# A change to a kernel

A Trainium2 kernel in Tile. Each change is traced through the code before it is run; then its result is given, and at the end why.

## The reference

~~~python
import jax, jax.numpy as jnp
from jax import lax
import numpy as np
D_MODEL = 1024
BATCH = 1
SEQ = 1024
DEPTH = 2
N_MIXERS = 2
NORM_EPS = 1e-5
DILATED_GROUPS = ((128, 1), (512, 4), (2048, 16))
N_GROUPS = len(DILATED_GROUPS)
ATTN_HEADS = 8
HEAD_DIM = D_MODEL // ATTN_HEADS
ATTN_WIDTH = ATTN_HEADS * HEAD_DIM
ATTN_IN = N_GROUPS * 3 * ATTN_WIDTH
ATTN_BLOCK = 128
ROPE_THETA = 10000.0
GLA_HEADS = 4
GLA_KEY_DIM = D_MODEL // 2
GLA_VAL_DIM = D_MODEL
GLA_DK = GLA_KEY_DIM // GLA_HEADS
GLA_DV = GLA_VAL_DIM // GLA_HEADS
GLA_GATE_RANK = 16
GLA_GATE_NORMALIZER = 16.0
GLA_CHUNK = 64
GLA_IN = 2 * GLA_KEY_DIM + 2 * GLA_VAL_DIM + GLA_GATE_RANK
D_FF = 4 * D_MODEL
kernel_name = "hybrid_dilated_attn_gla_sqrelu"
def rmsnorm(x, w):
    xf = x.astype(jnp.float32)
    y = xf * lax.rsqrt(jnp.mean(xf * xf, axis=-1, keepdims=True) + NORM_EPS)
    return (y * w.astype(jnp.float32)).astype(x.dtype)
def rope_tables(seq_len, dim):
    pos = jnp.arange(seq_len, dtype=jnp.float32)
    inv_freq = ROPE_THETA ** (-jnp.arange(0, dim, 2, dtype=jnp.float32) / dim)
    ang = pos[:, None] * inv_freq[None, :]
    return jnp.cos(ang), jnp.sin(ang)
def apply_rope(t, cos, sin):
    tf = t.astype(jnp.float32)
    half = tf.shape[-1] // 2
    t1, t2 = tf[..., :half], tf[..., half:]
    c = cos[None, :, None, :]
    s = sin[None, :, None, :]
    return jnp.concatenate([t1 * c - t2 * s, t2 * c + t1 * s], axis=-1)
def dilated_group_attention(q, k, v, dil, n_back):
    B, S, H, D = q.shape
    L = S // dil
    def to_res(t):
        return t.reshape(B, L, dil, H, D).transpose(0, 2, 3, 1, 4)
    C = min(ATTN_BLOCK, L)
    nb = -(-L // C)
    Lp = nb * C
    K = n_back + C
    qr = jnp.pad(to_res(q), ((0, 0), (0, 0), (0, 0), (0, Lp - L), (0, 0)))
    qr = qr.reshape(B, dil, H, nb, C, D)
    kv_pad = ((0, 0), (0, 0), (0, 0), (n_back, Lp - L), (0, 0))
    kr = jnp.pad(to_res(k), kv_pad)
    vr = jnp.pad(to_res(v), kv_pad)
    idx = jnp.arange(nb)[:, None] * C + jnp.arange(K)[None, :]
    kb = kr[:, :, :, idx, :]
    vb = vr[:, :, :, idx, :]
    s = jnp.einsum('bzhnqd,bzhnkd->bzhnqk', qr, kb)
    qi = jnp.arange(C)[:, None]
    kj = jnp.arange(K)[None, :]
    rel = qi - kj + n_back
    key_idx = jnp.arange(nb)[:, None, None] * C + kj[None] - n_back
    mask = (rel >= 0) & (rel <= n_back) & (key_idx >= 0)
    s = jnp.where(mask, s, -jnp.inf)
    m = jnp.max(s, axis=-1, keepdims=True)
    p = jnp.exp(s - m)
    l = jnp.sum(p, axis=-1)
    o = jnp.einsum('bzhnqk,bzhnkd->bzhnqd', p, vb) / l[..., None]
    lse = m[..., 0] + jnp.log(l)
    o = o.reshape(B, dil, H, Lp, D)[:, :, :, :L]
    o = o.transpose(0, 3, 1, 2, 4).reshape(B, S, H, D)
    lse = lse.reshape(B, dil, H, Lp)[:, :, :, :L]
    lse = lse.transpose(0, 3, 1, 2).reshape(B, S, H)
    return o, lse
def dilated_attention(h, w_in, w_out):
    B, S, _ = h.shape
    qkv = (h @ w_in).reshape(B, S, N_GROUPS, 3, ATTN_HEADS, HEAD_DIM)
    cos, sin = rope_tables(S, HEAD_DIM)
    outs, lses = [], []
    for g, (window, dil) in enumerate(DILATED_GROUPS):
        q = apply_rope(qkv[:, :, g, 0], cos, sin) * (HEAD_DIM ** -0.5)
        k = apply_rope(qkv[:, :, g, 1], cos, sin)
        v = qkv[:, :, g, 2].astype(jnp.float32)
        o_g, lse_g = dilated_group_attention(q, k, v, dil, window // dil)
        outs.append(o_g)
        lses.append(lse_g)
    alpha = jax.nn.softmax(jnp.stack(lses, axis=0), axis=0)
    o = jnp.sum(alpha[..., None] * jnp.stack(outs, axis=0), axis=0)
    return o.reshape(B, S, ATTN_WIDTH).astype(h.dtype) @ w_out
def gla_mixer(h, w_in, w_gate_up, b_gate, norm_w, w_out):
    B, S, _ = h.shape
    nc = S // GLA_CHUNK
    proj = h @ w_in
    s1 = GLA_KEY_DIM
    s2 = 2 * GLA_KEY_DIM
    s3 = s2 + GLA_VAL_DIM
    s4 = s3 + GLA_VAL_DIM
    q, k, v = proj[..., :s1], proj[..., s1:s2], proj[..., s2:s3]
    g_out, gate_lr = proj[..., s3:s4], proj[..., s4:]
    gk = gate_lr @ w_gate_up + b_gate
    log_a = jax.nn.log_sigmoid(gk.astype(jnp.float32)) / GLA_GATE_NORMALIZER
    def chunked(t, d):
        t = t.astype(jnp.float32).reshape(B, nc, GLA_CHUNK, GLA_HEADS, d)
        return t.transpose(0, 3, 1, 2, 4)
    qc = chunked(q, GLA_DK) * (GLA_DK ** -0.5)
    kc = chunked(k, GLA_DK)
    vc = chunked(v, GLA_DV)
    b = jnp.cumsum(chunked(log_a, GLA_DK), axis=-2)
    b_last = b[..., -1:, :]
    q_t = qc * jnp.exp(b)
    k_t = kc * jnp.exp(-b)
    causal = jnp.tril(jnp.ones((GLA_CHUNK, GLA_CHUNK), dtype=bool))
    A = jnp.where(causal, jnp.einsum('bhncd,bhnsd->bhncs', q_t, k_t), 0.0)
    o_intra = jnp.einsum('bhncs,bhnsv->bhncv', A, vc)
    U = jnp.einsum('bhncd,bhncv->bhndv', kc * jnp.exp(b_last - b), vc)
    decay = jnp.exp(b_last[..., 0, :])
    def step(state, inp):
        u, a = inp
        return a[..., None] * state + u, state
    init = jnp.zeros((B, GLA_HEADS, GLA_DK, GLA_DV), jnp.float32)
    _, s_prev = lax.scan(step, init, (jnp.moveaxis(U, 2, 0), jnp.moveaxis(decay, 2, 0)))
    s_prev = jnp.moveaxis(s_prev, 0, 2)
    o = o_intra + jnp.einsum('bhncd,bhndv->bhncv', q_t, s_prev)
    o = o.transpose(0, 2, 3, 1, 4).reshape(B, S, GLA_HEADS, GLA_DV)
    o = rmsnorm(o, norm_w)
    gate = jax.nn.silu(g_out.astype(jnp.float32)).reshape(B, S, GLA_HEADS, GLA_DV)
    o = (o * gate).reshape(B, S, GLA_VAL_DIM).astype(h.dtype)
    return o @ w_out
def sq_relu_mlp(h, w_up, w_down):
    a = jax.nn.relu(h @ w_up)
    return (a * a) @ w_down
def setup_inputs(seed: int = 0) -> dict:
    key = jax.random.key(seed)
    ks = jax.random.split(key, 16)
    n_attn = (DEPTH + 1) // N_MIXERS
    n_gla = DEPTH // N_MIXERS
    def w(k, shape, fan_in):
        return jax.random.normal(k, shape, jnp.float32) * (fan_in ** -0.5)
    def gain(k, shape):
        return 1.0 + 0.02 * jax.random.normal(k, shape, jnp.float32)
    return {
        "x": jax.random.normal(ks[0], (BATCH, SEQ, D_MODEL), jnp.float32),
        "norm_mix_w": gain(ks[1], (DEPTH, D_MODEL)),
        "norm_mlp_w": gain(ks[2], (DEPTH, D_MODEL)),
        "final_norm_w": gain(ks[3], (D_MODEL,)),
        "attn_w_in": w(ks[4], (n_attn, D_MODEL, ATTN_IN), D_MODEL),
        "attn_w_out": w(ks[5], (n_attn, ATTN_WIDTH, D_MODEL), ATTN_WIDTH),
        "gla_w_in": w(ks[6], (n_gla, D_MODEL, GLA_IN), D_MODEL),
        "gla_w_gate_up": w(ks[7], (n_gla, GLA_GATE_RANK, GLA_KEY_DIM), GLA_GATE_RANK),
        "gla_b_gate": 0.02 * jax.random.normal(ks[8], (n_gla, GLA_KEY_DIM), jnp.float32),
        "gla_norm_w": gain(ks[9], (n_gla, GLA_DV)),
        "gla_w_out": w(ks[10], (n_gla, GLA_VAL_DIM, D_MODEL), GLA_VAL_DIM),
        "mlp_w_up": w(ks[11], (DEPTH, D_MODEL, D_FF), D_MODEL),
        "mlp_w_down": w(ks[12], (DEPTH, D_FF, D_MODEL), D_FF),
    }
def reference(x, norm_mix_w, norm_mlp_w, final_norm_w, attn_w_in, attn_w_out,
              gla_w_in, gla_w_gate_up, gla_b_gate, gla_norm_w, gla_w_out,
              mlp_w_up, mlp_w_down):
    for i in range(DEPTH):
        h = rmsnorm(x, norm_mix_w[i])
        j = i // N_MIXERS
        if i % N_MIXERS == 0:
            x = x + dilated_attention(h, attn_w_in[j], attn_w_out[j])
        else:
            x = x + gla_mixer(h, gla_w_in[j], gla_w_gate_up[j], gla_b_gate[j],
                              gla_norm_w[j], gla_w_out[j])
        h = rmsnorm(x, norm_mlp_w[i])
        x = x + sq_relu_mlp(h, mlp_w_up[i], mlp_w_down[i])
    return rmsnorm(x, final_norm_w)
_drawn_inputs = setup_inputs
def setup_inputs(seed=0):
    import zlib
    import numpy as np
    out = dict(_drawn_inputs(seed))
    spreads = {}
    factors = {'norm_mix_w': 2.924,
     'final_norm_w': 9.054,
     'gla_b_gate': 8.0,
     'gla_norm_w': 20.291,
     'norm_mlp_w': 2.728}
    for name, (base, spread) in spreads.items():
        noise = np.random.default_rng([zlib.crc32(name.encode()), seed]).standard_normal(out[name].shape)
        drawn = base * np.exp(spread * noise) if base else spread * noise
        out[name] = __import__('jax').numpy.asarray(drawn.astype(out[name].dtype))
    for name, factor in factors.items():
        out[name] = (out[name] * factor).astype(out[name].dtype)
    return out
~~~

## The kernel

This version passes the check below. Parts that the changes do not touch are left out, as marked.

~~~python
import math
from collections import deque
from contextlib import ExitStack
import concourse.bass as bass
import concourse.tile as tile
from concourse import mybir
from concourse._compat import with_exitstack
F32 = mybir.dt.float32
F32R = mybir.dt.float32r
BF16 = mybir.dt.bfloat16
U32 = mybir.dt.uint32
AF = mybir.ActivationFunctionType
OP = mybir.AluOpType
# ... lines 14 to 16 left out
P = 128
D = 1024
S = 1024
NB = S // P
KT = D // P
HEADS = 8
HD = 128
# ... lines 24 to 36 left out
def hybrid_trunk(ctx, tc, x, norm_mix, norm_mlp, norm_fin, a_in, a_out, g_in, g_up, g_b, g_nw,
                 g_out, m_up, m_down, tab, msk, gmask, ident_d, out):
    nc = tc.nc
    pe, act, dve, pool, sp = nc.tensor, nc.scalar, nc.vector, nc.gpsimd, nc.sync
    cst = ctx.enter_context(tc.tile_pool(name="cst", bufs=1))
    wk = ctx.enter_context(tc.tile_pool(name="wk", bufs=1))
    psp = ctx.enter_context(tc.tile_pool(name="psp", bufs=8, space=PSUM))
    drp = ctx.enter_context(tc.tile_pool(name="drp", bufs=1, space=DRAM))
# ... lines 45 to 47 left out
    def k4(shape, dt, name):
        return wk.tile(shape, dt, name=name, tag="k4", bufs=25)
    def t2(shape, dt, name):
        return wk.tile(shape, dt, name=name, tag="t2", bufs=8)
    def r6(shape, name):
        return wk.tile(shape, F32, name=name, tag="r6", bufs=1)
    def sm(shape, name):
        return wk.tile(shape, F32, name=name, tag="sm", bufs=19)
    def bank(name):
        return psp.tile([P, 512], F32, name=name, tag="ps", bufs=8)
# ... lines 58 to 88 left out
    class Weights:
# ... lines 90 to 100 left out
        def add(self, src):
            self.slots.append(src)
# ... lines 103 to 109 left out
        def prep(self, eng=pool):
# ... lines 111 to 125 left out
            lo = k4(list(src.shape), F32R, "wlo")
# ... lines 127 to 151 left out
    a_in, a_out, g_in, g_out = a_in[0], a_out[0], g_in[0], g_out[0]
    ident = cst.tile([P, P], F32, name="ident")
# ... lines 154 to 156 left out
        sp.dma_start(t, bass.AP(tensor=row.tensor, offset=row.offset, ap=[[0, P], [1, D]]))
        return t
    def mm3(ps, sh, sl, mh, ml, start, stop):
        pe.matmul(ps, sh, mh, start=start, stop=False)
        pe.matmul(ps, sh, ml, start=False, stop=False)
        pe.matmul(ps, sl, mh, start=False, stop=stop)
    def split(hi, lo, src, on_act=True):
# ... lines 164 to 167 left out
        dve.tensor_tensor(lo, src, hi.bitcast(F32), op=OP.subtract)
# ... lines 169 to 172 left out
        act.activation(t, ss, AF.Ln, scale=scale, bias=eps)
        dve.tensor_scalar(v, ss, scale, EPS, op0=OP.mult, op1=OP.add)
        act.activation(y, t, AF.Exp, scale=-0.5)
# ... lines 176 to 190 left out
    def norm_scale(rows, wbc, step=512, y=None):
        y = row_rstd(rows) if y is None else y
        xn = [k4([P, D], F32, "xn") for _ in rows]
        for c in range(0, D, step):
            sl = slice(c, c + step)
            for i, r in enumerate(rows):
                if wbc is None:
                    dve.tensor_scalar(xn[i][:, sl], r[:, sl], y[:, i:i + 1], None, op0=OP.mult)
                else:
                    dve.scalar_tensor_tensor(xn[i][:, sl], r[:, sl], y[:, i:i + 1], wbc[:, sl], op0=OP.mult, op1=OP.mult)
        return xn
    def transpose_pair(src, hi, lo):
        ps = bank("pT").rearrange("p (k t) -> p k t", k=2)
        for k in range(2):
            for i in range(2):
                pe.transpose(ps[:, k, 128 * i:128 * i + 128], src(k, i), ident)
        split(hi, lo, ps)
    def turn_eight(srcs):
        ps = [bank("pT") for _ in range(2)]
        for n, src in enumerate(srcs):
            for e in range(2):
                k = slice(64 * e, 64 * e + 64)
                pe.transpose(ps[e][:, 64 * n:64 * n + 64], src[k, :], ident[k, k], tile_position=(64 * e, 0))
        return ps
    class Split:
        def __init__(self, hi, lo):
            self.hi, self.lo = hi, lo
        @staticmethod
        def at(tiles, k):
            n = 4 // len(tiles)
            return tiles[k // n][:, k % n, :]
        def parts(self, k):
            return self.at(self.hi, k), self.at(self.lo, k)
    def pieces(c, *sets):
        n = max(len(s) for s in sets)
        sl = slice(256 * c, 256 * c + 256)
        for j in range(n):
            yield tuple(s[j][:, :, sl] if len(s) == n else s[0][:, 2 * j:2 * j + 2, sl] for s in sets)
    class Halves:
        def __init__(self, xs, wbc, up, spill):
            self.xs, self.wbc, self.up, self.spill = xs, wbc, up, spill
            self.xn, self.y = {}, {}
            one = lambda name, dt: [h8([P, 4, 512], dt, name)]
            self.one = one
# ... lines 235 to 238 left out
        def norm(self, p, step=512):
            self.xn[p] = norm_scale([self.xs[p][:, 0, :], self.xs[p][:, 1, :]], self.wbc, step, self.y.pop(p, None))
            if self.spill is not None:
                sp.dma_start(self.spill[256 * p:256 * p + 256, :].rearrange("(i p) d -> p i d", p=P), self.xs[p])
        def turn(self, p, pairs=(0, 2, 1, 3)):
            if p % 2 == 0 and (p // 2, 0) not in self.a:
                for k in range(2):
                    self.a[p // 2, k] = self.one("a", F32)
            xn = self.xn[p]
            if self.wbc is not None:
                for c in range(2):
# ... lines 250 to 252 left out
                    for e, ps in enumerate(turn_eight([xn[i][:, n:n + 128] for n in cols for i in range(2)])):
                        act.activation(dst[:, :, :, e, :], ps.rearrange("p (k i t) -> p k i t", k=4, i=2), AF.Copy)
                return
            for kp in pairs:
                ps = bank("pT").rearrange("p (k t) -> p k t", k=2)
                for k in range(2):
                    for i in range(2):
                        c = 256 * kp + 128 * k
                        pe.transpose(ps[:, k, 128 * i:128 * i + 128], xn[i][:, c:c + 128], ident)
# ... lines 262 to 276 stand in the diff
            ps, s = self.ps[c, kp], self.up.h[("a11", "a12")[c]]
            for k in range(2):
# ... lines 279 to 290 stand in the diff
                h[name] = Split(hi(name + "h", F32R), lo(name + "l", F32R))
            s = h[name]
            for x, t in pieces(c, src, s.hi):
                act.activation(t, x, AF.Copy)
            for x, t, r in pieces(c, src, s.hi, s.lo):
                dve.tensor_tensor(r, x, t.bitcast(F32), op=OP.subtract)
        def combine(self, c, to, x, y, op):
            for t, u, v in pieces(c, to, x, y):
                dve.tensor_tensor(t, u, v, op=op)
        def cut(self, name, c):
            a = self.a
            src = {"a11": a.get((0, 0)), "a12": a.get((0, 1)), "a22": a.get((1, 1)),
                   "s1": getattr(self, "s1", None), "s2": getattr(self, "s2", None),
                   "s3": a.get((1, 0)), "s4": a.get((0, 1))}[name]
            self.split(name, src, c, self.one, self.two if name in ("s2", "s3", "s4") else self.one)
        def sum3(self):
            a = self.a
            for c in range(2):
                self.combine(c, a[1, 0], a[0, 0], a[1, 0], OP.subtract)
        def sum4(self):
            a = self.a
            for c in range(2):
                self.combine(c, a[0, 1], a[0, 1], self.s2, OP.subtract)
        def sum1(self, c):
            if c == 0:
                self.s1, self.s2 = self.two("s1", F32), self.two("s2", F32)
            self.combine(c, self.s1, self.a[1, 0], self.a[1, 1], OP.add)
        def sum2(self, c):
            self.combine(c, self.s2, self.s1, self.a[0, 0], OP.subtract)
        def middle(self, tb):
            if tb == 3:
                self.turn(0)
            elif tb == 4:
                self.split("a11", self.a[0, 0], 0, self.one, self.one)
                self.split("a12", self.a[0, 1], 0, self.one, self.one)
            elif tb == 5:
                self.turn(1)
            elif tb == 6:
                self.split("a11", self.a[0, 0], 1, self.one, self.one)
                self.split("a12", self.a[0, 1], 1, self.one, self.one)
            elif tb == 7:
                self.turn(2)
        def after(self, tb):
            up = self.up
            if tb == 7:
                self.sum1(0)
# ... lines 337 to 346 left out
        def finish(self):
            up, a = self.up, self.a
            P1, P2, P6, P5, P7, P4, P3 = range(7)
            def split(name, src, lo):
                for c in range(2):
                    self.split(name, src, c, self.one, lo)
# ... lines 353 to 358 left out
            self.turn(3)
# ... lines 360 to 502 left out
    class Ahead:
# ... lines 504 to 509 left out
        def plan(self, p):
# ... lines 511 to 513 left out
            def load():
                r["x"] = self.raw_tiles()
                for k in range(2):
                    for c, src in self.take(p, k):
                        sp.dma_start(r["x"][k][:, :, c:c + src.shape[-1]], src)
# ... lines 519 to 525 left out
            def cut(hi, lo, src, *stored):
                act.activation(hi, src, AF.Copy)
                def rest():
                    dve.tensor_tensor(lo, src, hi.bitcast(F32), op=OP.subtract)
                    if stored:
                        put(*stored)
                self.behind.append(rest)
            def less(dst, a, b):
                dve.tensor_tensor(dst, a, b, op=OP.subtract)
            def one():
                pair("ah", "al")
                cut(o["ah"][:, 0], o["al"][:, 0], block(0, 0))
                cut(o["ah"][:, 1], o["al"][:, 1], block(1, 0), "ah", "al")
# ... lines 539 to 563 left out
    class Trickle:
# ... lines 565 to 576 left out
        def rows(self, k):
            if k < 0:
                return
            raw, scale = self.raw.pop(k), gnw[:, k % 2:k % 2 + 1]
            both = [k4([P, D], F32R, n) for n in ("whi", "wlo")]
            act.activation(both[0], raw, AF.Copy, scale=scale)
            def rest():
                dve.scalar_tensor_tensor(both[1], raw, scale, both[0].bitcast(F32), op0=OP.mult, op1=OP.subtract)
                for t, to in zip(both, wout[k]):
                    sp.dma_start(to, t.bitcast(F32))
            self.behind.append(rest)
        def plan(self, p):
            r = {}
            def load():
                t = wk.tile([P, 3, 4, DK], F32, name="traw", tag="r6", bufs=1)
                x = t2([P, 4, DK], F32, "traw1")
                r.update(b11=t[:, 0], b12=t[:, 1], b22=t[:, 2], b21=x)
                for n, (k, b) in (("b11", (0, 0)), ("b21", (1, 0)), ("b22", (1, 1)), ("b12", (0, 1))):
                    sp.dma_start(r[n], cols(g_in, 512 * b + DK * p, DK, 4 * k, 4))
            def cut(src, hi, lo, i, j):
                both = k4([P, 2, 4, DK], F32R, "tb")
                h, l = both[:, 0], both[:, 1]
                act.activation(h, r[src], AF.Copy)
                def rest():
                    dve.tensor_tensor(l, r[src], h.bitcast(F32), op=OP.subtract)
                    for t, n, k in ((h, hi, i), (l, lo, j)):
                        sp.dma_start(self.out[p][PARTS.index(n)][:, 512 * k:512 * k + 512]
                                     .rearrange("p (a b) -> p a b", a=4), t.bitcast(F32))
                self.behind.append(rest)
# ... lines 606 to 634 left out
    class Up:
# ... lines 636 to 644 left out
        def load(self, p):
            if p < NP:
                self.raw[p] = [k4([P, 4, 256], F32, "raw") for _ in range(2)]
                for k in range(2):
                    sp.dma_start(self.raw[p][k], cols(self.w, 256 * p, 256, 4 * k, 4))
# ... lines 650 to 659 left out
        def cut(self, hi, lo, src):
            act.activation(hi, src, AF.Copy)
            self.remain(lambda: dve.tensor_tensor(lo, src, hi.bitcast(F32), op=OP.subtract))
        def remain(self, fn):
            fn()
# ... lines 665 to 704 left out
        def product(self, p, s, ks=range(4)):
# ... lines 706 to 713 left out
            first = s in (0, 1, 3, 5)
# ... lines 715 to 747 left out
        def add(self, p, s):
            st = self.st[p]
            if s == 1:
                c = st["c11"] = t2([P, 512], F32, "c11")
                dve.tensor_tensor(c, st["Y"], st["e1"], op=OP.add)
            elif s == 5:
                dve.tensor_tensor(st["rb"][:, 0, :], st["Z"], st["e3"], op=OP.add)
            else:
                c = st["c12"] = t2([P, 512], F32, "c12")
                dve.tensor_tensor(c, st["V"], st["e2"], op=OP.add)
# ... lines 758 to 770 left out
        def sums(self, p):
            st = self.st.pop(p)
            c11, c12, rb = st["c11"], st["c12"], st["rb"]
            s = k4([P, 2, 512], F32, "s12")
            dve.tensor_tensor(s[:, 0, :], rb[:, 0, :], rb[:, 1, :], op=OP.add)
            dve.tensor_tensor(s[:, 1, :], s[:, 0, :], c11, op=OP.subtract)
            self.store(p, 3, s)
            u = k4([P, 2, 512], F32, "s34")
            dve.tensor_tensor(u[:, 0, :], c11, rb[:, 0, :], op=OP.subtract)
            dve.tensor_tensor(u[:, 1, :], c12, s[:, 1, :], op=OP.subtract)
            self.store(p, 5, u)
        def run(self, tail):
# ... lines 783 to 789 left out
            for p in range(3, NP):
                first = 2 if p == 3 else 0
# ... lines 792 to 828 left out
    rscr = drp.tile([S], F32, name="rscr")
# ... lines 830 to 835 left out
    class Values:
# ... lines 837 to 845 left out
        def load(self, n):
            if n >= self.STEPS:
                return
            g, q, m = self.place(n)
            if q == 5:
                return
            k, c = self.BLOCKS[q]
            if q in (1, 2):
                t = self.kept[g, q, m] = k4([P, 2, 512], F32, "kept")
            else:
                t = self.raw[n] = k4([P, 2, 512], F32, "raw")
            sp.dma_start(t, cols(self.w, self.first[g] + 512 * c, 512, 4 * k + 2 * m, 2))
# ... lines 858 to 861 left out
        def total(self, n):
# ... lines 863 to 881 left out
        def rounded(self, n):
            if n not in self.t:
                self.total(n)
            t = self.t.pop(n)
            hi = k4([P, 2, 512], F32R, "dh")
            act.activation(hi, t, AF.Copy)
            self.cut[n] = hi, t
        def remain(self, n):
            hi, t = self.cut[n]
            lo = k4([P, 2, 512], F32R, "dl")
            dve.tensor_tensor(lo, t, hi.bitcast(F32), op=OP.subtract)
            self.cut[n] = hi, lo
        def product(self, n, blocks=range(4), apart=False):
# ... lines 895 to 899 left out
            th, tl = self.cut[n]
# ... lines 901 to 918 left out
        def add(self, name, s, t, g):
            c = self.c.pop((name, t))
            self.total_of(name, s, t, c)
            half, quad = divmod({"c11": 0, "c12": 1, "c21": 2, "c22": 3}[name], 2)
            row = 512 * half + 128 * t
            sp.dma_start(self.put(g)[row:row + 128, 512 * quad:512 * quad + 512], c)
        def total_of(self, name, s, t, c):
            dve.tensor_tensor(c, self.acc[s][t], c, op=OP.add)
        def sums(self, n):
# ... lines 928 to 981 left out
    def at(t, fn, rank=5):
# ... lines 983 to 1007 left out
    scale = HD ** -0.5
    class Attention:
# ... lines 1010 to 1034 left out
        def turn(self, j):
            tile_, row = self.st[j]
            pt = tile_[:, 0, :].rearrange("p (i k) -> p i k", i=2)
            ps = bank("pP")
            n = 0
            for i in range(2):
                for s in range(keys_of(self.g, 2 * j + i)[1]):
                    pe.transpose(ps[:, 128 * n:128 * n + 128], pt[:, i, 128 * s:128 * s + 128], ident)
                    n += 1
            act.activation(tile_[:, 1, :128 * n], ps[:, :128 * n], AF.Copy)
# ... lines 1045 to 1076 left out
    class Classes(Attention):
        def scores(self, j):
# ... lines 1079 to 1081 left out
            for b in range(8):
                for e in range(2):
                    sl = slice(128 * b + 64 * e, 128 * b + 64 * e + 64)
# ... lines 1085 to 1096 left out
        def turn(self, j):
            if j < 3:
                return
            ps = bank("pP")
            for i in range(4):
                sl = slice(128 * i, 128 * i + 128)
                pe.transpose(ps[:, sl], self.pt[:, 0, sl], ident)
            act.activation(self.pt[:, 1, :], ps, AF.Copy)
# ... lines 1105 to 1120 left out
    class Heads(Up):
# ... lines 1122 to 1129 left out
        def load(self, p):
            if p < self.count:
                h, g = divmod(p, NG)
                self.raw[p] = [k4([P, 4, 256], F32, "raw") for _ in range(2)]
                for k in range(2):
                    for b in range(2):
                        sp.dma_start(self.raw[p][k][:, :, 128 * b:128 * b + 128],
                                     self.w[:, 4 * k:4 * k + 4, 3 * g + b, HD * h:HD * h + HD])
        def column(self, p, b, half, bank_, e):
# ... lines 1139 to 1144 left out
            def turn():
                sl = slice(512 * half, 512 * half + 512)
# ... lines 1147 to 1160 left out
        def remain(self, fn):
            if self.behind:
                at(clock[0] + 1, fn, 8)
            else:
                fn()
# ... lines 1166 to 1207 left out
        rows = (h8([P, 4, NG, HD + 2], F32, "rows") if h == HEADS - 1 and half else
                r6([P, 4, NG, HD + 2], "rows"))
# ... lines 1210 to 1224 left out
    def merge_scale(rows, e, t):
        for g in range(NG):
            act.activation(rows[:, t, g, 0:HD], rows[:, t, g, 0:HD], AF.Copy, scale=e[:, t, g:g + 1])
    def merge_join(rows, eng):
        o = t2([P, 4, HD], F32, "om")
        eng.tensor_tensor(o, rows[:, :, 0, 0:HD], rows[:, :, 1, 0:HD], op=OP.add)
        eng.tensor_tensor(o, o, rows[:, :, 2, 0:HD], op=OP.add)
# ... lines 1232 to 1238 left out
    def merges(h, done):
        rows, part = {}, {}
        def load(half):
            rows[half] = merge_load(h, half)
        def start(half):
            part[half] = merge_weights(rows[half])
        def finish(half):
            done(h, half, merge(rows.pop(half), *part.pop(half)))
        return load, start, finish
    oT1 = {}
    def second(n, kp):
        if (n, kp) not in oT1:
            oT1[n, kp] = (k4([P, 2, 512], F32R, "o1h"), k4([P, 2, 512], F32R, "o1l"))
        return oT1[n, kp]
    def t_half1(p, kp, o):
        hi, lo = second(p // 2, kp)
        sl = slice(256 * (p % 2), 256 * (p % 2) + 256)
        transpose_pair(lambda k, i: o[i][:, 128 * k:128 * k + 128], hi[:, :, sl], lo[:, :, sl])
    def t_head(h, half, o):
        kp, k = divmod(h - 4, 2)
        hi, lo = second(half, kp)
        ps = bank("pT")
        for b in range(4):
            pe.transpose(ps[:, 128 * b:128 * b + 128], o[:, b, :], ident)
        split(hi[:, k, :], lo[:, k, :], ps)
# ... lines 1264 to 1276 left out
    def plan_merges(h, c):
        rows, part = {}, {}
        def load(half):
            rows[half] = merge_load(h, half)
        def weigh(half):
            part[half] = merge_weights(rows[half])
        def join(half):
            del part[half]
            merged(h, half, merge_join(rows.pop(half), dve))
        for half in range(2):
# ... lines 1287 to 1289 left out
                t += 9
            at(t + 4, lambda half=half: weigh(half), 9)
            at(t + 5, lambda half=half: merge_shares(rows[half], *part[half]), 9)
            for n in range(4):
                at(t + 6 + n, lambda half=half, n=n: merge_scale(rows[half], part[half][1], n), 9)
            at(t + 10, lambda half=half: join(half), 9)
    vals = RawValues(a_in, [(3 * g + 2) * AW for g in range(NG)], lambda g: vscr[:, g, :])
# ... lines 1297 to 1313 stand in the diff
    vals.load(2)
    vals.load(3)
    for p in range(1, NB // 2):
        for i in range(2):
            load_x0(p, i)
    sp.dma_start(masks[:, 0:256], msk[:, 0:256])
    for e in range(2):
# ... lines 1321 to 1327 stand in the diff
        ss = sums[half] = sm([P, 4], "ss")
        for t in range(4):
            row = x0[2 * half + t // 2][t % 2]
            if t % 2:
                dve.scalar_tensor_tensor(k4([P, D], F32, "junk"), row, 1.0, row, op0=OP.mult, op1=OP.mult,
                                         accum_out=ss[:, t:t + 1])
            else:
# ... lines 1335 to 1349 stand in the diff
    hs.first_high(0, 0)
    hs.first_low(0, 0)
    vals.rounded(2)
    hs.first_high(0, 1)
# ... lines 1354 to 1359 stand in the diff
    squares(0)
    hs.turn(1, (2, 3))
    hs.cut("a12", 1)
    hs.turn(1, (0, 1))
    vals.product(3, [0, 1], True)
    vals.load(4)
# ... lines 1366 to 1384 stand in the diff
    hs.sum1(1)
    vals.remain(5)
    vals.product(3, [2, 3])
    vals.product(4, [0, 1], True)
    hs.cut("s1", 1)
    vals.load(6)
    vals.load(7)
    hs.sum2(0)
    hs.cut("s2", 0)
    vals.product(5, [0, 1], True)
    vals.total(6)
    vals.rounded(6)
    hs.sum2(1)
    vals.remain(6)
    vals.sums(5)
    hs.cut("s2", 1)
# ... lines 1401 to 1403 left out
    hs.sum4()
    vals.product(5, [2, 3], True)
    hs.cut("s4", 0)
    vals.load(9)
    roots(1)
    vals.prep(8)
    hs.cut("s4", 1)
    vals.sums(6)
    vals.load(10)
    vals.product(6)
    hs.sum3()
    vals.sums(7)
# ... lines 1416 to 1418 left out
    for c in range(2):
        hs.cut("s3", c)
    vals.load(12)
    def raw_h8():
        t = h8([P, 2, 4, 256], F32, "praw")
        return [t[:, k] for k in range(2)]
    ahead = Ahead(up_columns(0), raw_h8, wpre[0])
    for n in range(8, vals.STEPS):
# ... lines 1427 to 1432 stand in the diff
            ctab = h8([P, 2, S], F32, "tab")
            sp.dma_start(ctab[:, 0, :], tab[:, 0, :])
            sp.dma_start(ctab[0:64, 1, :], tab[64:128, 1, :])
            sp.dma_start(ctab[64:128, 1, :], tab[0:64, 1, :])
        if n == vals.STEPS - 3:
            rrow = k4([P, S], F32, "rrow")
            sp.dma_start(rrow, bass.AP(tensor=rscr.tensor, offset=rscr.offset, ap=[[0, P], [1, S]]))
            for c in range(2):
                dve.tensor_tensor(ctab[:, c, :], ctab[:, c, :], rrow, op=OP.mult)
# ... lines 1442 to 1449 left out
        vals.sums(n)
# ... lines 1451 to 1453 left out
    for t in range(4):
        vals.add("c21", "B", t, NG - 1)
    class Turned:
        def __init__(self, o, src_x):
            self.o, self.n, self.src_x, self.loaded = o, 0, src_x, set()
            self.xs = [h8([P, 2, D], F32, "xs") for _ in range(4)]
# ... lines 1460 to 1466 left out
        def turn(self, p):
            if self.n == p < 4:
                self.n += 1
                t = self.o[p]
                hi, lo = (t[p // 2][:, :, 256 * (p % 2):256 * (p % 2) + 256].rearrange(
                    "p k (i e t) -> p k i e t", e=2, t=64) for t in self.t)
                for e, ps in enumerate(turn_eight([t[:, i, 128 * k:128 * k + 128] for k in range(4) for i in range(2)])):
                    split(hi[:, :, :, e, :], lo[:, :, :, e, :], ps.rearrange("p (k i t) -> p k i t", k=4, i=2))
    ol = []
    turned = Turned(ol, x[0])
    for p in range(heads.count):
# ... lines 1478 to 1480 left out
        if p == heads.count - 1:
            for k in range(0, KT, 2):
# ... lines 1483 to 1488 left out
            at(c + 8, lambda: turned.turn(0), 7)
            at(c + 9, lambda: (turned.load_x(0), turned.load_x(1)))
            at(c + 11, lambda: turned.turn(1), 7)
# ... lines 1492 to 1497 left out
    def tail():
# ... lines 1499 to 1501 left out
        load, start, finish = merges(HEADS - 1, merged)
        rows = {}
# ... lines 1504 to 1506 left out
        def turn(half, h):
            t_head(h, half, rows[half][:, :, HD * (h - 4):HD * (h - 4) + HD])
# ... lines 1509 to 1513 left out
        for t, half, h in ((10, 0, 4), (12, 0, 5), (14, 0, 6), (22, 1, 4), (24, 1, 5), (26, 1, 6)):
            at(c + t, lambda half=half, h=h: turn(half, h))
        at(c + 16, lambda: (load(0), load(1)), 9)
        for half, t in ((0, 22), (1, 26)):
            at(c + t, lambda half=half: start(half), 9)
        for half, t in ((0, 24), (1, 28)):
# ... lines 1520 to 1522 left out
    def out_proj(layer, wbc_row, o, up):
# ... lines 1524 to 1573 left out
        wbc = load_norm_w(wbc_row)
# ... lines 1575 to 1587 left out
    class Down:
# ... lines 1589 to 1617 left out
        def prep(self, n):
# ... lines 1619 to 1640 left out
            for src in (self.sin.pop(n), t):
                hi, lo = k4([P, 2, 512], F32R, "dh"), k4([P, 2, 512], F32R, "dl")
# ... lines 1643 to 1645 left out
        def product(self, n, blocks=range(4)):
# ... lines 1647 to 1651 left out
            sh, sl, th, tl = self.cut[n]
# ... lines 1653 to 1658 left out
        def add(self, s, half, t, n):
            tb = 4 * half + t
            x = self.xs[tb // 2][:, tb % 2, 512 * n:512 * n + 512]
            dve.tensor_tensor(x, self.acc[s][t], x, op=OP.add)
        def load_x(self, p):
            self.xs[p] = h8([P, 2, D], F32, "xs")
# ... lines 1665 to 1675 left out
        def run(self):
            ADDS = (None, ("B", 0, 0), ("A", 0, 0), ("B", 1, 1), ("A", 0, 1), ("B", 0, 1), ("A", 1, 0))
# ... lines 1678 to 1696 left out
        def rows(self, tb):
            return self.xs[tb // 2][:, tb % 2, :]
        def hook(self, n):
            if n == 40:
                self.wbc = load_norm_w(self.next_norm)
            if self.spill is not None:
                if n == 40:
                    self.keys = Keys()
                    self.halves = Halves(self.xs, self.wbc, self.keys, self.spill)
# ... lines 1706 to 1710 left out
                if n in (45, 46):
                    self.halves.turn(n - 45)
                if n in (46, 47):
                    self.halves.cut("a11", n - 46)
                    self.halves.cut("a12", n - 46)
                if n >= 49:
                    self.keys.fetch(n - 49, "a")
            elif 44 <= n < 48:
                tb = n - 44
                o = k4([P, D], F32, "fin")
                y = row_rstd([self.rows(tb)])
                dve.scalar_tensor_tensor(o, self.rows(tb), y[:, 0:1], self.wbc, op0=OP.mult, op1=OP.mult)
                sp.dma_start(out[0, 128 * tb:128 * tb + 128, :], o)
            elif n >= 52:
                for t in (2 * (n - 52), 2 * (n - 52) + 1):
                    self.fin[t] = (sm([P, 2], "ss"), k4([P, D], F32, "fin"))
                    self.half_out(t, 1)
# ... lines 1728 to 1734 stand in the diff
                dve.tensor_tensor(o[:, sl], r, self.wbc[:, sl], op=OP.mult)
                dve.tensor_scalar(ss[:, 1:2], ss[:, 1:2], 1.0 / D, EPS, op0=OP.mult, op1=OP.add)
        def run_end(self):
            if self.spill is not None:
                for p in range(2):
                    for n in range(53, 56):
                        self.product(n, [2 * p, 2 * p + 1])
                    for t in range(2 * p, 2 * p + 2):
                        self.add("B", 1, t, 0)
# ... lines 1744 to 1747 left out
            def root(t):
                ss = self.fin[t][0]
                v, y, r = chain[t] = tuple(sm([P, 1], n) for n in "vyt")
                act.activation(r, ss[:, 0:1], AF.Ln, scale=1.0 / D, bias=ss[:, 1:2])
                dve.tensor_scalar(v, ss[:, 0:1], 1.0 / D, ss[:, 1:2], op0=OP.mult, op1=OP.add)
                act.activation(y, r, AF.Exp, scale=-0.5)
            def small(t):
                v, y, r = chain.pop(t)
                dve.scalar_tensor_tensor(r, y, y, v, op0=OP.mult, op1=OP.mult)
                dve.tensor_scalar(r, r, -0.5, 1.5, op0=OP.mult, op1=OP.add)
                dve.tensor_tensor(y, y, r, op=OP.mult)
                return y
            def upper(t, y):
                o = self.fin[t][1][:, 512:]
                act.activation(o, o, AF.Copy, scale=y)
# ... lines 1763 to 1777 stand in the diff
                root(t)
            y = small(3)
            upper(3, y)
            lower(3, y)
    def mlp(i, up, next_norm, spill):
        d = Down(i, next_norm, spill)
# ... lines 1784 to 1790 left out
    def gate_loads():
        sp.dma_start(gm, gmask)
        sp.dma_start(bgate, g_b[0].rearrange("(h p) -> p h", p=P))
        low["raw"] = t2([P, KT, RANK], F32, "lraw")
        sp.dma_start(low["raw"], cols(g_in, 3072, RANK))
        low["up"] = t2([P, 512], F32, "gup")
        for i in range(6):
            sp.dma_start(low["up"][RANK * i:RANK * i + RANK, :], g_up[0])
    def gate_weights():
        gc = low["gc"] = wk.tile([P, 1024], F32R, name="gc", tag="r6", bufs=1)
        up = low.pop("up")
        act.activation(gc[:96, 0:512], up[:96, :], AF.Copy)
        dve.tensor_tensor(gc[32:64, 0:512], up[32:64, :], gc[32:64, 0:512].bitcast(F32), op=OP.subtract)
# ... lines 1804 to 1806 left out
        def thrice(dst, src):
# ... lines 1808 to 1810 left out
            act.activation(dst[:, :, :, :RANK], src, AF.Copy)
            dve.tensor_tensor(dst[:, :, :, RANK:], src, dst[:, :, :, :RANK].bitcast(F32), op=OP.subtract)
        raw = low.pop("raw")
        low["w"] = k4([P, KT, 96], F32R, "lw")
        thrice(low["w"], raw)
        d = t2([P, 4, RANK], F32, "ld")
        dve.tensor_tensor(d, raw[:, 4:, :], raw[:, :4, :], op=OP.subtract)
        low["wd"] = t2([P, 4, 96], F32R, "lwd")
        thrice(low["wd"], d)
    class Keys(Up):
        def __init__(self):
            self.ahead, self.count = wpre[2], GH
            self.h = {}
            self.raw, self.part, self.t, self.st = {}, {}, {}, {}
        def keep(self, p, b, half, x, y):
            c = t2([P, 512], F32, "qk")
# ... lines 1827 to 1835 left out
        def add(self, p, s):
            st = self.st[p]
            if s == 1:
                self.keep(p, 0, 0, st["Y"], st["e1"])
            elif s == 5:
                self.keep(p, 0, 1, st["Z"], st["e3"])
            else:
                self.keep(p, 1, 0, st["V"], st["e2"])
    up = Up(0)
    out_proj(0, norm_mlp[0], turned, up)
    halves = mlp(0, up, norm_mix[1], xscr)
# ... lines 1847 to 1850 left out
        ps = bank("pl")
# ... lines 1852 to 1861 left out
        ps = bank("pg")
# ... lines 1863 to 1865 left out
    class Gate:
        def __init__(self, h, half, z=None):
            self.h, self.half, self.z = h, half, z
            self.d = dec[h][:, :, 4 * half:4 * half + 4]
        def load(self):
            self.qk = k4([P, 2, 512], F32, "qk2")
            sp.dma_start(self.qk, qks[self.h][self.half])
        def first(self):
# ... lines 1874 to 1928 left out
    class Silu:
        def __init__(self, i, q):
            self.at = lambda t: t[256 * i:256 * i + 256, 512 * q:512 * q + 512].rearrange("(b p) c -> p b c", p=P)
        def load(self):
            self.z = k4([P, 2, 512], F32, "gz")
            sp.dma_start(self.z, self.at(zscr))
        def first(self):
# ... lines 1936 to 1958 left out
        def add(self, name, s, t, g):
            if g == 0:
                return Values.add(self, name, s, t, g)
            c = self.c.pop((name, t))
            half, quad = divmod({"c11": 0, "c12": 1, "c21": 2, "c22": 3}[name], 2)
            if (quad, half) not in self.V:
                self.V[quad, half] = h8([P, 4, 512], F32, "V")
            dve.tensor_tensor(self.V[quad, half][:, t, :], self.acc[s][t], c, op=OP.add)
# ... lines 1967 to 1969 left out
    for n, (h, half) in enumerate(((0, 1), (1, 1), (0, 0), (1, 0))):
# ... lines 1971 to 1977 left out
    for t, h, half in ((0, 2, 1), (2, 3, 1), (3, 2, 0), (10, 3, 0)):
# ... lines 1979 to 1982 left out
    class Pair:
# ... lines 1984 to 2013 left out
        def turn(self, j):
            if j == 0:
                self.kd = [k4([P, NB, DK], F32, "kd") for _ in range(2)]
            for i in range(2):
                pk = bank("pk").rearrange("p (b d) -> p b d", d=DK)
                for n in range(4):
                    pe.transpose(pk[:, n, :], self.kT[i][:, 4 * j + n, :], ident)
                act.activation(self.kd[i][:, 4 * j:4 * j + 4, :], pk, AF.Copy)
# ... lines 2022 to 2074 left out
    one, two = Pair(0), Pair(2)
# ... lines 2076 to 2117 left out
    def turn(p):
        ol[p] = one.y.pop(p)
        turned.turn(p)
    def t_y(p):
        t = two.y.pop(p)
        for kp in range(2):
# ... lines 2124 to 2157 left out
    up = Up(1)
# ... lines 2159 to 2197 left out
~~~

## The check

Each version is built for the chip and then run in the instruction-level simulator with its race detector on. The run must end, and the outputs must be finite and agree with the reference within bounds. A version can fail by a data race, a semaphore race, a deadlock, NaN or inf, wrong values, a read of memory that it has not written, or a refusal by the build. The simulator fills memory that was never written with NaN and refuses most reads of bytes that still belong to an earlier tile. Tile gives a tile its slot at its first write; tiles of one tag take their slots in the order in which the code first writes them, while other ready work may be reordered; a deadlock over slots is found when the kernel is built.

## Change 1, to the kernel above

~~~diff
--- before.py
+++ after.py
@@ -262,15 +262,16 @@
                 dst = self.a[p // 2, kp // 2][0][:, 2 * (kp % 2):2 * (kp % 2) + 2, 256 * (p % 2):256 * (p % 2) + 256]
                 for k in range(2):
                     act.activation(dst[:, k, :], ps[:, k, :], AF.Copy, scale=self.wcol[:, 2 * kp + k:2 * kp + k + 1])
-        def first_turn(self, c):
+        def first_turn(self, c, kps=(0, 1)):
             name = ("a11", "a12")[c]
-            self.a[0, c] = self.one("a", F32)
-            self.up.h[name] = Split(self.one(name + "h", F32R), self.one(name + "l", F32R))
+            if kps[0] == 0:
+                self.a[0, c] = self.one("a", F32)
+                self.up.h[name] = Split(self.one(name + "h", F32R), self.one(name + "l", F32R))
             self.ps = getattr(self, "ps", {})
-            for kp in range(2):
+            for kp in kps:
                 ps = self.ps[c, kp] = bank("pT").rearrange("p (k t) -> p k t", k=2)
-                for k in range(2):
-                    for i in range(2):
+                for i in range(2):
+                    for k in range(2):
                         col = 512 * c + 256 * kp + 128 * k
                         pe.transpose(ps[:, k, 128 * i:128 * i + 128], self.xn[0][i][:, col:col + 128], ident)
         def first_high(self, c, kp):
@@ -279,12 +280,16 @@
                 n = 2 * kp + k
                 act.activation(s.hi[0][:, n, :256], ps[:, k, :], AF.Copy, scale=self.wcol[:, 4 * c + n:4 * c + n + 1])
         def first_low(self, c, kp):
-            ps, s, a = self.ps.pop((c, kp)), self.up.h[("a11", "a12")[c]], self.a[0, c]
+            ps, s = self.ps[c, kp], self.up.h[("a11", "a12")[c]]
             for k in range(2):
                 n = 2 * kp + k
-                dve.tensor_scalar(a[0][:, n, :256], ps[:, k, :], self.wcol[:, 4 * c + n:4 * c + n + 1], None, op0=OP.mult)
-            sl = slice(2 * kp, 2 * kp + 2)
-            dve.tensor_tensor(s.lo[0][:, sl, :256], a[0][:, sl, :256], s.hi[0][:, sl, :256].bitcast(F32), op=OP.subtract)
+                dve.scalar_tensor_tensor(s.lo[0][:, n, :256], ps[:, k, :], self.wcol[:, 4 * c + n:4 * c + n + 1],
+                                         s.hi[0][:, n, :256].bitcast(F32), op0=OP.mult, op1=OP.subtract)
+        def first_keep(self, c, kp):
+            ps, a = self.ps.pop((c, kp)), self.a[0, c]
+            for k in range(2):
+                n = 2 * kp + k
+                act.activation(a[0][:, n, :256], ps[:, k, :], AF.Copy, scale=self.wcol[:, 4 * c + n:4 * c + n + 1])
         def split(self, name, src, c, hi, lo):
             h = self.up.h
             if name not in h:
@@ -1297,17 +1302,19 @@
     warm = t2([P, 512], F32, "warm")
     dve.memset(warm, 0.0)
     ps = bank("pw")
-    for n in range(3):
-        pe.matmul(ps, warm[:, :128], warm, start=True, stop=True)
-    wcol = sm([P, KT], "wcol")
+    for n in (512, 256):
+        pe.matmul(ps[:, :n], warm[:, :128], warm[:, :n], start=True, stop=True)
     x0 = [[k4([P, D], F32, "x0") for _ in range(2)] for _ in range(NB // 2)]
-    def load_x0(p, i, sl=slice(0, D)):
-        sp.dma_start(x0[p][i][:, sl], x[0, 256 * p + 128 * i:256 * p + 128 * i + 128, sl])
+    def load_x0(p, i, sl=slice(0, D), eng=sp):
+        eng.dma_start(x0[p][i][:, sl], x[0, 256 * p + 128 * i:256 * p + 128 * i + 128, sl])
+    wrow = t2([P, 512], F32, "wrow")
     load_x0(0, 0, slice(512, D))
+    load_x0(0, 1, slice(512, D), act)
     sp.dma_start(ident, ident_d)
-    load_x0(0, 1, slice(512, D))
-    sp.dma_start(wcol, norm_mix[0].rearrange("(k p) -> p k", p=P))
-    vals.load(0)
+    sp.dma_start(wrow[:KT, :P], norm_mix[0].rearrange("(k p) -> k p", p=P))
+    t = vals.raw[0] = k4([P, 2, 512], F32, "raw")
+    for k in range(2):
+        sp.dma_start(t[:, k, :], a_in[512 + 128 * k:640 + 128 * k, vals.first[0]:vals.first[0] + 512])
     vals.load(1)
     for i in range(2):
         load_x0(0, i, slice(0, 512))
@@ -1321,7 +1328,7 @@
         k = slice(64 * e, 64 * e + 64)
         sp.dma_start(masks[k, 256:320], msk[k, 128 + 64 * e:192 + 64 * e])
     hs = Halves(None, None, vals, None)
-    hs.wcol = wcol
+    wcol = hs.wcol = sm([P, KT], "wcol")
     hs.xn = dict(enumerate(x0))
     sums = {}
     def squares(half):
@@ -1335,15 +1342,29 @@
                 act.activation(t2([P, D], BF16, "junk"), row, AF.Square, accum_out=ss[:, t:t + 1])
     def roots(half):
         y = vals.roots[half] = rstd_of(sums[half], 4, 1.0 / D)
-        sp.dma_start(rscr[512 * half:512 * half + 512].rearrange("(t p) -> p t", p=P), y)
-    hs.first_turn(1)
+    def spread(half):
+        ps = bank("pT")
+        pe.transpose(ps[:4, :P], vals.roots[half], ident)
+        t = t2([P, 512], F32, "rrow")
+        act.activation(t[:4, :P], ps[:4, :P], AF.Copy)
+        sp.dma_start(rscr[512 * half:512 * half + 512].rearrange("(t p) -> t p", p=P), t[:4, :P])
+    ps = bank("pT")
+    pe.transpose(ps[:, :KT], wrow[:KT, :P], ident[:KT, :KT])
+    act.activation(wcol, ps[:, :KT], AF.Copy)
+    hs.first_turn(1, (0,))
+    th = k4([P, 2, 512], F32R, "dh")
+    vals.cut[0] = th, vals.raw.pop(0)
+    dve.tensor_copy(th[:, 0, :], vals.cut[0][1][:, 0, :])
     hs.first_high(1, 0)
+    act.activation(th[:, 1, :], vals.cut[0][1][:, 1, :], AF.Copy)
+    hs.first_turn(1, (1,))
     hs.first_low(1, 0)
-    vals.rounded(0)
+    vals.remain(0)
     hs.first_high(1, 1)
-    vals.remain(0)
+    vals.rounded(1)
+    hs.first_keep(1, 0)
     hs.first_low(1, 1)
-    vals.rounded(1)
+    hs.first_keep(1, 1)
     vals.remain(1)
     vals.product(0, [0, 1], True)
     hs.first_turn(0)
@@ -1354,6 +1375,8 @@
     vals.remain(2)
     hs.first_low(0, 1)
     vals.rounded(3)
+    hs.first_keep(0, 0)
+    hs.first_keep(0, 1)
     vals.remain(3)
     vals.product(1, [0, 1], True)
     vals.product(2, [0, 1], True)
@@ -1366,19 +1389,22 @@
     vals.load(5)
     hs.cut("a11", 1)
     roots(0)
-    vals.product(0, [2, 3])
+    vals.product(0, [2], True)
+    hs.turn(2, (0, 2))
+    vals.product(0, [3], True)
+    hs.turn(2, (1, 3))
     vals.sums(2)
+    hs.sum1(0)
     vals.product(1, [2, 3])
+    hs.cut("s1", 0)
     vals.sums(4)
+    hs.turn(3)
+    spread(0)
+    vals.total(4)
+    vals.rounded(4)
+    vals.sums(3)
     squares(1)
-    hs.turn(2)
-    hs.sum1(0)
-    hs.cut("s1", 0)
     vals.product(2, [2, 3])
-    vals.total(4)
-    hs.turn(3)
-    vals.sums(3)
-    vals.rounded(4)
     vals.total(5)
     vals.remain(4)
     vals.rounded(5)
@@ -1427,6 +1453,8 @@
         if n == 9:
             for c in range(2):
                 hs.cut("a22", c)
+        if n == 14:
+            spread(1)
         if n >= 10:
             ahead.step()
         if n == vals.STEPS - 4:
@@ -1728,7 +1756,7 @@
         def half_out(self, t, n):
             ss, o = self.fin[t]
             sl = slice(512 * n, 512 * n + 512)
-            r = self.rows(4 + t)[:, sl]
+            r = self.rows(4 + t)[:, sl] if n else self.acc["B"][t]
             junk = t2([P, 512], F32, "junk")
             act.activation(junk, r, AF.Square, accum_out=ss[:, n:n + 1])
             if n:
@@ -1763,15 +1791,16 @@
                 (sp if t < 3 else act).dma_start(out[0, 512 + 128 * t:640 + 128 * t, 512:], o)
             def lower(t, y):
                 o = self.fin.pop(t)[1][:, :512]
-                dve.scalar_tensor_tensor(o, self.rows(4 + t)[:, :512], y, self.wbc[:, :512], op0=OP.mult, op1=OP.mult)
+                dve.scalar_tensor_tensor(o, self.acc["B"][t], y, self.wbc[:, :512], op0=OP.mult, op1=OP.mult)
                 sp.dma_start(out[0, 512 + 128 * t:640 + 128 * t, :512], o)
+            for t in range(4):
+                dve.tensor_tensor(self.acc["B"][t], self.acc["B"][t], self.rows(4 + t)[:, :512], op=OP.add)
             for t in range(4):
                 self.product(54, [t])
                 self.product(55, [t])
                 if t:
                     y = small(t - 1)
                     upper(t - 1, y)
-                self.add("B", 1, t, 0)
                 if t:
                     lower(t - 1, y)
                 self.half_out(t, 0)
~~~

### Trace

**Step 1. The hunks in order.**
- `first_turn` takes `kps`, creates its tiles only when `kps[0] == 0`, and swaps its transpose loops. Touches one "ps" bank per `kp`.
- `first_low` fuses multiply and subtract from PSUM. New `first_keep` fills `a[0, c]` on ACT and pops the bank.
- Startup: two warm matmuls instead of three; `wcol` comes from a row load `wrow` (t2) and a transpose; one x0 load moves to the ACT queue; raw tile 0 is loaded by hand.
- `wcol` becomes an sm tile made after `hs`.
- `roots` loses its DMA; `spread` transposes the roots (bank, t2 tile) and stores to `rscr`. Step 0 is rounded by hand into `th`.
- `first_keep(0, *)` is placed before `remain(3)`.
- `turn(2)`, `sum1(0)`, `cut("s1", 0)`, `turn(3)`, `sums(3)`, `total(4)`, `rounded(4)` move earlier; `squares(1)` moves later.
- `spread(1)` at `n == 14`.
- `half_out` and `lower` read `acc["B"][t]`; the residual is added into `acc` before the last products.

**Step 2. `first_turn` by hand.** Is everything created once? The call `(1, (0,))` has `kps[0] == 0`: a, hi and lo are made, and bank (1,0) is filled. The call `(1, (1,))` reuses them, and `getattr(self, "ps", {})` keeps the dictionary. `first_turn(0)` uses the default `(0, 1)`. Each transpose writes its own 128 columns of the bank, so swapping k and i alters no address.

**Step 3. `first_low` operands.** in0 is PSUM, the scalar is a [P,1] SBUF column, and in1 is hi in SBUF. The Trainium skill allows a VectorE instruction at most one tensor input from PSUM; there is one. hi is written by `first_high(c, kp)` earlier in each order: (1,0) high then low; (1,1) high, `rounded(1)`, keep(1,0), low. The result ps·w − hi is the same remainder as before.

**Step 4. `first_keep`.** Who reads `a[0, c]` columns 0–255 before it? `cut("a12", 1)` and `cut("a11", 1)` read columns 256 up, and `sum2` runs far later. All four keeps are called, so the pops match. ACT and DVE read the same bank; Tile orders same-bank pairs of two engines, so no collision remains.

**Step 5. Banks at startup.** Is there a cycle over the eight? "pw" 1, wcol 1, (1,0) and (1,1) 2. Those last two are released by keeps standing before `product(0, [0, 1], True)`. `first_turn(0)` takes two, released by the keeps before `product(1, ...)`. Nothing between them asks for a bank in the printed lines. It closes at `hs.first_keep(0, 1)`.

**Step 6. `wcol`.** `wrow[:KT, :P]` is [8,128], loaded as "(k p) -> k p". Its transpose with `ident[:8, :8]` gives [128,8], where column k, partition p is norm[128k+p], the former layout. Only rows 0–7 and columns 0–127 are read, and those were loaded. ident's DMA precedes. The ACT copy into `wcol` precedes the first `first_high`. The warm matmul narrows to 256 columns of a fully memset tile; its result is not read in the printed lines.

**Step 7. Raw tile 0.** Rows 512+128k are k-tiles 4 and 5, at the first 512 columns of group 0. The first product pairs with a12 (x columns 512 up), so b21 is the right block. `vals.raw.pop(0)` gives the tile, `cut[0] = th, raw`. `th[:, 0]` is written by DVE, `th[:, 1]` by ACT; both precede `vals.remain(0)`, which unpacks that pair, subtracts and replaces it. `total(0)` is skipped; its body and `BLOCKS` are left out, but q = 0 is not among the `kept` blocks.

**Step 8. `spread`.** The roots are [128,4] (the old DMA stored them as "p t"). The transpose gives [4,128] in `ps[:4, :P]`, copied to `t[:4, :P]`, stored as "(t p) -> t p": the same bytes of `rscr`. spread(0) follows `roots(0)`; spread(1) at n = 14 follows `roots(1)`, which stands before the loop. `rrow` is read at `n == vals.STEPS - 3`. With seven products, two halves and three groups, STEPS appears to be 42, so the read is at 39, after 14. The t2 holders at n = 14 are left out.

**Step 9. Moved block.** `turn(2, (0, 2))` creates `a[1, 0]` and `a[1, 1]`; `turn(2, (1, 3))` finds them present and fills the rest. `sum1(0)` reads columns 0–255, which `turn(2)` wrote; `sum1(1)` still follows `turn(3)`. Columns 256 up of a12 are cut before `product(0, [2], True)`. Blocks [2] and [3] cover the old [2, 3]; the product body is left out.

**Step 10. k4 slots.** With `squares(1)` later, x0[2] and x0[3] stay longer while junk is wanted. Around `sum1(0)`: x0 4, kept 4, pieces of steps 1–3 6, s1 perhaps 2 (`two` is left out): 16. After product 1 two leave; the dh of step 4 and two junks add three: 17 of 25. No wait on a later instruction is visible. `sums(3)` now precedes `product(2, [2, 3])`; its body is left out. It already ran before `product(3, [2, 3])`, so it does not wait for the whole of that product, but whether it needs product 2 cannot be read here.

**Step 11. The end.** Is x added once? The old `add("B", 1, t, 0)` is gone from the loop; the new loop does `acc += rows(4 + t)[:, :512]`, the same slice (tb = 4+t, n = 0). Products 54 and 55 follow. If they add into `acc`, the sum is merely reordered. Could they overwrite? Product 53 belongs to the same last run in the spill branch, all before one add, so 54 and 55 must accumulate. `half_out(t, 0)` reads acc after both; the `if n:` part uses r only for n = 1, where r remains rows. `lower` reads the same acc, one turn later, and t = 3 after the loop. Nothing printed reads the un-updated x columns afterwards.

Could acc lie in PSUM, with a DVE write into an open group? If products 54 and 55 add into `acc`, it must, since TensorE writes to PSUM only; whether its group is open there cannot be read here, as Down's lines are left out.

**Step 12. Forecast.** No visible line breaks order, layout or capacity. The riskiest new access is the read of `acc["B"][t]` in `half_out` and `lower`, closed by the preceding add loop and `self.product(55, [t])`. Residual doubt lies in `sums(3)` and the t2 slots at n = 14. A pass is expected.

Verdict before the run: it passes the check (chance of passing: 76 in 100).

### Result

The version passed the check. It also gave the right result on a Trainium2 chip.

## Why change 1 passed

A near version gave wrong values:

~~~text
output 0 (1, 1024, 1024): relative error 5.366e-01 (under 2e-2 is asked for); farthest at (0, 67, 16): 12.410548210144043 for -30.858901977539062
~~~

From that version to this one:

~~~diff
--- before.py
+++ after.py
@@ -1315,5 +1315,5 @@
     t = vals.raw[0] = k4([P, 2, 512], F32, "raw")
     for k in range(2):
-        sp.dma_start(t[:, k, :], a_in[512 + 128 * k:640 + 128 * k, vals.first[0] + 512:vals.first[0] + 1024])
+        sp.dma_start(t[:, k, :], a_in[512 + 128 * k:640 + 128 * k, vals.first[0]:vals.first[0] + 512])
     vals.load(1)
     for i in range(2):
~~~

The easiest place to break is the hand-written load that replaces `vals.load(0)`. The removed call took its rows and columns from `place` and `BLOCKS`; the new one writes them out: rows `512 + 128 * k:640 + 128 * k`, that is 512–639 and 640–767, and columns `vals.first[0]:vals.first[0] + 512`.

`hs.first_turn(1, (0,))` turns x columns 512 up into a12, and `vals.product(0, [0, 1], True)` is the first product. Its partner is b21: contraction rows 512 up, first 512 output columns. `Trickle` names it the same way, `("b21", (1, 0))`. `vals.cut[0] = th, vals.raw.pop(0)` hands the tile over as step 0's high part and source; `vals.remain(0)` makes the low part.

The near version differs only in the column slice, `vals.first[0] + 512:vals.first[0] + 1024`, which is b22. Shape, tile, writer and order are unchanged, so nothing is unwritten or unordered; a12 merely multiplies the wrong weights over 256 contraction rows of group 0. The message shows exactly that kind of failure: finite values, relative error 5.366e-01, 12.41 against -30.86. The deciding rule, which block step 0 holds, is read from its pairing with a12 and from the naming in `Trickle`; `place` and `BLOCKS` are left out, and the two runs confirm it.

The trace in hindsight. The forecast was right. Step 7 decided it: it recomputed rows 512 up and "the first 512 columns of group 0", matched them with a12 and concluded "b21 is the right block". The near version's single differing line confirms that.

Steps 8, 10 and 11 rested partly on left-out lines: 42 steps in all, the size of `two`, whether products 54 and 55 accumulate, and where the accumulators lie. The pass settles that these did no harm in the build, the simulator or the reported chip run; it does not show the exact counts. Step 10's sum itself holds: 4 + 4 + 6 + 2 = 16, then 16 - 2 + 3 = 17.

To carry over. When a hand-written load replaces an indexed loader call, recompute both its row and its column range and match them with the operand the first consumer pairs it with; where the source is a fully written input, a wrong block of the same shape gives only wrong values.
